# Rescheduling the mixer's block-sum DMA chain, the rstd job order and the layer-norm / spatial-gate step tables

A Trainium2 kernel in raw Bass, reviewed for correctness before it was run.

## The reference

~~~python
import jax, jax.numpy as jnp
from jax import lax
import numpy as np
D_MODEL = 1024
BATCH = 1
SEQ = 1024
DEPTH = 1
CHUNK = 64
N_MEM = 256
EPS = 1e-6
GLA_HEADS = 4
GLA_DK = 64
GLA_DV = 128
GLA_WIDTH = GLA_HEADS * GLA_DV
GLA_KW = GLA_HEADS * GLA_DK
GATE_RANK = 16
GATE_TAU = 16.0
SG_WIDTH = D_MODEL - GLA_WIDTH
SG_GROUPS = 4
SG_GROUP_CH = SG_WIDTH // SG_GROUPS
SG_BLOCK = 128
X_HEADS = 4
X_HEAD_DIM = D_MODEL // X_HEADS
D_FF = -(-8 * D_MODEL // (3 * 256)) * 256
OFF_Q = 0
OFF_K = OFF_Q + GLA_KW
OFF_V = OFF_K + GLA_KW
OFF_G = OFF_V + GLA_WIDTH
OFF_A = OFF_G + GLA_WIDTH
OFF_U = OFF_A + GATE_RANK
OFF_SV = OFF_U + SG_WIDTH
D_IN = OFF_SV + SG_WIDTH
kernel_name = "hybrid_gla_gmlp_memxattn_sandwich"
def rmsnorm(x, g):
    xf = x.astype(jnp.float32)
    y = xf * lax.rsqrt(jnp.mean(xf * xf, axis=-1, keepdims=True) + EPS)
    return (y * g.astype(jnp.float32)).astype(x.dtype)
def layernorm(x, g, b):
    xf = x.astype(jnp.float32)
    mu = jnp.mean(xf, axis=-1, keepdims=True)
    var = jnp.mean(jnp.square(xf - mu), axis=-1, keepdims=True)
    y = (xf - mu) * lax.rsqrt(var + EPS)
    return (y * g.astype(jnp.float32) + b.astype(jnp.float32)).astype(x.dtype)
def gla_mixer(q, k, v, g, a_lr, w_gate_up, b_gate, onorm):
    B, S, _ = q.shape
    nc = S // CHUNK
    qc = q.reshape(B, nc, CHUNK, GLA_HEADS, GLA_DK).astype(jnp.float32) * (GLA_DK ** -0.5)
    kc = k.reshape(B, nc, CHUNK, GLA_HEADS, GLA_DK).astype(jnp.float32)
    vc = v.reshape(B, nc, CHUNK, GLA_HEADS, GLA_DV).astype(jnp.float32)
    loga = jax.nn.log_sigmoid((a_lr @ w_gate_up + b_gate).astype(jnp.float32)) / GATE_TAU
    loga = loga.reshape(B, nc, CHUNK, GLA_HEADS, GLA_DK)
    cum = jnp.cumsum(loga, axis=2)
    cum_end = cum[:, :, -1:]
    k_dec = kc * jnp.exp(cum_end - cum)
    u_c = jnp.einsum('bnchk,bnchv->nbhkv', k_dec, vc)
    a_c = jnp.moveaxis(jnp.exp(cum_end[:, :, 0]), 1, 0)
    def step(state, inp):
        a, u = inp
        state = a[..., None] * state + u
        return state, state
    s0 = jnp.zeros((B, GLA_HEADS, GLA_DK, GLA_DV), jnp.float32)
    _, states = lax.scan(step, s0, (a_c, u_c))
    o = jnp.einsum('bnchk,nbhkv->bnchv', qc, states).reshape(B, S, GLA_HEADS, GLA_DV)
    o = o * lax.rsqrt(jnp.mean(o * o, axis=-1, keepdims=True) + EPS)
    o = o.reshape(B, S, GLA_WIDTH) * onorm.astype(jnp.float32)
    return (o * jax.nn.silu(g.astype(jnp.float32))).astype(q.dtype)
def spatial_gating_mixer(u, sv, ln_g, ln_b, w_s, b_s):
    B, S, _ = u.shape
    nb = S // SG_BLOCK
    u = jax.nn.gelu(u)
    sv = layernorm(jax.nn.gelu(sv), ln_g, ln_b)
    pos = jnp.arange(SG_BLOCK) // CHUNK
    mask = (pos[None, :] <= pos[:, None]).astype(w_s.dtype)
    svb = sv.reshape(B, nb, SG_BLOCK, SG_GROUPS, SG_GROUP_CH)
    z = jnp.einsum('gij,bnjgc->bnigc', w_s * mask, svb) + b_s.T[None, None, :, :, None]
    return u * z.reshape(B, S, SG_WIDTH)
def memory_cross_attention(xn, memn, w_xq, w_xkv, w_xo):
    B, S, _ = xn.shape
    q = (xn @ w_xq).reshape(B, S, X_HEADS, X_HEAD_DIM)
    kv = memn @ w_xkv
    k = kv[..., :D_MODEL].reshape(B, N_MEM, X_HEADS, X_HEAD_DIM)
    v = kv[..., D_MODEL:].reshape(B, N_MEM, X_HEADS, X_HEAD_DIM)
    s = jnp.einsum('bshd,bmhd->bhsm', q, k).astype(jnp.float32) * (X_HEAD_DIM ** -0.5)
    p = jax.nn.softmax(s, axis=-1).astype(v.dtype)
    o = jnp.einsum('bhsm,bmhd->bshd', p, v).reshape(B, S, D_MODEL)
    return o @ w_xo
def swiglu_ffn(xn, w_gu, w_down):
    h = xn @ w_gu
    return (jax.nn.silu(h[..., :D_FF]) * h[..., D_FF:]) @ w_down
def setup_inputs(seed: int = 0) -> dict:
    key = jax.random.key(seed)
    ks = jax.random.split(key, 24)
    L = DEPTH
    def w(k, shape, fan_in):
        return jax.random.normal(k, shape, jnp.float32) * (fan_in ** -0.5)
    def gain(k, shape):
        return 1.0 + 0.02 * jax.random.normal(k, shape, jnp.float32)
    def small(k, shape):
        return 0.02 * jax.random.normal(k, shape, jnp.float32)
    return {
        "x": jax.random.normal(ks[0], (BATCH, SEQ, D_MODEL), jnp.float32),
        "mem": jax.random.normal(ks[1], (BATCH, N_MEM, D_MODEL), jnp.float32),
        "norm_mix_pre": gain(ks[2], (L, D_MODEL)),
        "w_in": w(ks[3], (L, D_MODEL, D_IN), D_MODEL),
        "w_gate_up": w(ks[4], (L, GATE_RANK, GLA_KW), GATE_RANK),
        "b_gate": 0.5 + 0.1 * jax.random.normal(ks[5], (L, GLA_KW), jnp.float32),
        "gla_onorm": gain(ks[6], (L, GLA_WIDTH)),
        "sg_ln_g": gain(ks[7], (L, SG_WIDTH)),
        "sg_ln_b": small(ks[8], (L, SG_WIDTH)),
        "w_spatial": 0.5 * w(ks[9], (L, SG_GROUPS, SG_BLOCK, SG_BLOCK), SG_BLOCK),
        "b_spatial": gain(ks[10], (L, SG_GROUPS, SG_BLOCK)),
        "w_out": w(ks[11], (L, GLA_WIDTH + SG_WIDTH, D_MODEL), GLA_WIDTH + SG_WIDTH),
        "norm_mix_post": gain(ks[12], (L, D_MODEL)),
        "norm_x_pre": gain(ks[13], (L, D_MODEL)),
        "norm_mem": gain(ks[14], (L, D_MODEL)),
        "w_xq": w(ks[15], (L, D_MODEL, D_MODEL), D_MODEL),
        "w_xkv": w(ks[16], (L, D_MODEL, 2 * D_MODEL), D_MODEL),
        "w_xo": w(ks[17], (L, D_MODEL, D_MODEL), D_MODEL),
        "norm_x_post": gain(ks[18], (L, D_MODEL)),
        "norm_ffn_pre": gain(ks[19], (L, D_MODEL)),
        "w_ffn_gu": w(ks[20], (L, D_MODEL, 2 * D_FF), D_MODEL),
        "w_ffn_down": w(ks[21], (L, D_FF, D_MODEL), D_FF),
        "norm_ffn_post": gain(ks[22], (L, D_MODEL)),
    }
def reference(x, mem, norm_mix_pre, w_in, w_gate_up, b_gate, gla_onorm, sg_ln_g, sg_ln_b,
              w_spatial, b_spatial, w_out, norm_mix_post, norm_x_pre, norm_mem, w_xq, w_xkv,
              w_xo, norm_x_post, norm_ffn_pre, w_ffn_gu, w_ffn_down, norm_ffn_post):
    for l in range(DEPTH):
        xn = rmsnorm(x, norm_mix_pre[l])
        h = xn @ w_in[l]
        gla_out = gla_mixer(h[..., OFF_Q:OFF_K], h[..., OFF_K:OFF_V], h[..., OFF_V:OFF_G],
                            h[..., OFF_G:OFF_A], h[..., OFF_A:OFF_U],
                            w_gate_up[l], b_gate[l], gla_onorm[l])
        sg_out = spatial_gating_mixer(h[..., OFF_U:OFF_SV], h[..., OFF_SV:D_IN],
                                      sg_ln_g[l], sg_ln_b[l], w_spatial[l], b_spatial[l])
        mix = jnp.concatenate([gla_out, sg_out], axis=-1) @ w_out[l]
        x = x + rmsnorm(mix, norm_mix_post[l])
        xa = memory_cross_attention(rmsnorm(x, norm_x_pre[l]), rmsnorm(mem, norm_mem[l]),
                                    w_xq[l], w_xkv[l], w_xo[l])
        x = x + rmsnorm(xa, norm_x_post[l])
        f = swiglu_ffn(rmsnorm(x, norm_ffn_pre[l]), w_ffn_gu[l], w_ffn_down[l])
        x = x + rmsnorm(f, norm_ffn_post[l])
    return x
_drawn_inputs = setup_inputs
def setup_inputs(seed=0):
    import zlib
    import numpy as np
    out = dict(_drawn_inputs(seed))
    spreads = {}
    factors = {'gla_onorm': 5.458,
     'sg_ln_g': 8.0,
     'sg_ln_b': 8.0,
     'b_spatial': 5.197,
     'norm_mix_post': 3.613,
     'norm_x_pre': 4.205,
     'norm_mem': 2.992,
     'norm_x_post': 13.821,
     'norm_ffn_pre': 11.247,
     'norm_ffn_post': 22.961}
    for name, (base, spread) in spreads.items():
        noise = np.random.default_rng([zlib.crc32(name.encode()), seed]).standard_normal(out[name].shape)
        drawn = base * np.exp(spread * noise) if base else spread * noise
        out[name] = __import__('jax').numpy.asarray(drawn.astype(out[name].dtype))
    for name, factor in factors.items():
        out[name] = (out[name] * factor).astype(out[name].dtype)
    return out
~~~

## The kernel before

This version passed the check below.

Parts that the change does not touch are left out, as marked.

~~~python
from contextlib import ExitStack
import concourse.bass as bass
from concourse import mybir
F32 = mybir.dt.float32
F32R = mybir.dt.float32r
ACT = mybir.ActivationFunctionType
ALU = mybir.AluOpType
AX = mybir.AxisListType
P = 128
EPS = 1e-6
CHUNK = 64
HEADS = 4
DK, DV = 64, 128
RANK = 16
GATE_TAU = 16.0
MM_BANKS = 3
LAG = 3
RING = 8
def build(nc, x, x_t, mem, mem_t, w_in, w_a, w_gate_up, b_gate, sg_ln_g, sg_ln_b,
          w_spatial, w_out, norm_mix_post, w_xq, w_xkv,
          w_xo, norm_x_post, norm_ffn_pre, w_ffn_gu, w_ffn_down, norm_ffn_post, out):
    _, T, D = x.shape
    NM = mem.shape[1]
    KT, TT, MT = D // P, T // P, NM // P
    CW = 512
    GW = HEADS * DV
    KW = HEADS * DK
    DFF = w_ffn_down.shape[1]
    FT = DFF // P
    FP = FT // 2
    XD = D // HEADS
# ... lines 32 to 34 left out
    s_dram = nc.dram_tensor("score_weights", [8, P, 2 * CW], F32, kind="Internal").ap()
    o_dram = nc.dram_tensor("output_weights", [8, P, 2 * CW], F32, kind="Internal").ap()
    x_dram = nc.dram_tensor("residual", [TT, P, D], F32, kind="Internal").ap()
    h_dram = {name: nc.dram_tensor("hidden_" + name, [FP, P, CW], F32, kind="Internal").ap()
              for name in ("a11", "a12", "a21", "a22", "s1", "s2", "s3", "s4")}
    wd_dram = nc.dram_tensor("down_sums", [FP, P, 4, CW], F32, kind="Internal").ap()
    t_dram = [{name: nc.dram_tensor(f"block_{st}_{name}", [2, P, 2 * CW], F32, kind="Internal").ap()
               for name in ("t1", "t2", "t3", "t4")} for st in ("vg", "su")]
    CHUNKS = [("xk", 0), ("xk", 1), ("xq", 0), ("xq", 1), ("xv", 0), ("xv", 1), ("xo", 0), ("xo", 1),
              ("qk", 0), ("wo", 0), ("wo", 1),
              ("s", 0), ("s", 1), ("o", 0), ("o", 1)]
    CNO = {c: n for n, c in enumerate(CHUNKS)}
    SRC = {"xk": (w_xkv, 0), "xv": (w_xkv, 8), "xo": (w_xo, 0), "qk": (w_in, 0), "wo": (w_out, 0), "s": (s_dram, 0), "o": (o_dram, 0)}
    NPIECE = 4 * len(CHUNKS)
    NRAW, NRAW_DEEP, DEEP = 3, 7, 20
# ... lines 50 to 60 left out
    NSPLIT = splits(NPIECE - 1)
    WARM = 13
    SEQ = [("p1", 0), ("p2", 0), ("p1", 1), ("p2", 1)]
# ... lines 64 to 69 left out
    PNO = {p: n for n, p in enumerate(SEQ)}
    WD_LAG = 2
    NPROD = len(SEQ)
    T_OF = {"p5": 1, "p7": 2, "p6": 3, "p4": 4}
    DOWN = ["p1", "p2", "p6", "p5", "p7", "p3", "p4"]
    A_OF = {"p1": "a11", "p2": "a12", "p6": "s2", "p5": "s1", "p7": "s3", "p3": "s4", "p4": "a22"}
    B_OF = {"p5": 0, "p7": 1, "p4": 2, "p6": 3}
    PAIRS = len(DOWN) * FP
    def pair_in_ring(m):
        return m < PAIRS - FP
    ORDER = []
# ... lines 81 to 85 left out
    POS = {m: n for n, m in enumerate(ORDER)}
    STEPS = []
# ... lines 88 to 95 left out
            STEPS += [("o", h, t) for h in range(2) for t in range(4)]
            STEPS += [("o", h, t) for t in range(4, TT) for h in range(2)]
        elif name != "o":
            STEPS += [(name, b, t) for t in range(TT)]
    SNO = {s: n for n, s in enumerate(STEPS)}
    def chunk_of(s):
        if s[0] in ("vg", "su"):
            return None
        return CNO[("qk", 0)] if s[0] in ("q", "k") else CNO[(s[0], s[1])]
    FIRST = {chunk_of(s): n for n, s in reversed(list(enumerate(STEPS)))}
    LAST = {chunk_of(s): n for n, s in enumerate(STEPS)}
    BLOCKS = ["p1", "p2", "p6", "p5", "p3", "p7", "p4"]
    ONTO = ("p6", "p7", "p4")
    NB = 2 * len(BLOCKS)
    VG, SU = SNO["vg", 0, 0], SNO["su", 0, 0]
    def block_end(q):
        return SNO[("vg", "su")[q // NB], q % NB // 2, 3] + 1
    SUF_AT = {VG + t: t for t in range(TT)}
    KV_AT = dict(zip([VG + s for s in (9, 12, 15, 18, 26, 29, 32, 35)], range(TT)))
    O_AT = {n + 2: t for n, t in KV_AT.items()}
    GLA_AT = dict(zip([VG + s for s in (20, 21, 22, 23, 30, 33, 36, 39)], range(TT)))
    BN_AT = dict(zip([SU + s for s in (11, 12, 13, 14, 25, 26, 27, 28)], range(TT)))
    LN_AT = {n + 1: t for n, t in BN_AT.items()}
    SG_AT = dict(zip([SU + s for s in (18, 19, 20, 21, 27, 28, 29, 30)], range(TT)))
    MIX_AT = {n + (t < 4): t for n, t in SG_AT.items()}
    MIX_TR = [SU + s for s in (21, 23, 25, 26, 29, 30, 31, 32)]
    S_NO = {"s1": 0, "s2": 1, "s4": 2, "s3": 3}
    S_MAKE_AT = {SNO["k", 0, 0]: "s1", SNO["k", 0, 2]: "s2", VG + 2: "s4"}
    S_SPLIT_AT = {SNO["k", 0, 3]: "s1", VG + 4: "s2", VG + 5: "s4", VG + 10: "s3"}
    BLOCK_AT = {SNO["k", 0, 5]: 0, SNO["k", 0, 6]: 1}
    for q in range(2, 2 * NB):
        BLOCK_AT[block_end(q) - 6 + q % 2] = q
    def freed_by(s):
        if s[0] in ("vg", "su"):
            return None
        return "dve" if s[0] in ("xk", "xq", "xv", "q", "wo", "o") else "act"
    def free_count(n, who):
        return sum(freed_by(s) == who for s in STEPS[:n + 1])
    TR_AT = {n: [] for n in range(len(STEPS) + LAG)}
    for t in range(TT):
        TR_AT[MIX_TR[t]].append(("mix", t))
        TR_AT[SNO["wo", 1, t | 1] + LAG].append(("xn2", t))
        TR_AT[SNO["s", 1, t | 1] + LAG].append(("probs", t))
        TR_AT[SNO["o", 1, t | 1 if t < 4 else t] + LAG].append(("xn3", t))
    XT_AT = dict(zip((12, 15, 25, 26, 27, 28, 30, 32), (0, 1, 6, 7, 2, 3, 4, 5)))
    XT_NO = {k: n for n, k in enumerate(XT_AT.values())}
    XT_BEFORE = dict(zip((10, 12, 14, 16, 18, 20, 22, 24), XT_AT.values()))
    X_SQUARE = {24: (0,), 26: (1,), 48: (2,), 49: (3, 4), 50: (5, 6), 51: (7,)}
    TRS = [g for n in sorted(TR_AT) for g in TR_AT[n]]
    TRNO = {g: n for n, g in enumerate(TRS)}
    TR_PAIR = [0 if kind == "mix" else (i + 1) % 2 if kind == "xn3" else (n + 1) % 2 for n, (kind, i) in enumerate(TRS)]
    SPLIT_AT = {n: [] for n in range(len(STEPS))}
    for c, (name, b) in enumerate(CHUNKS):
        if c == 0:
            continue
        at = {("xq", 1): [("xq", 0, j) for j in (0, 2, 4, 6)],
              ("xv", 0): [("xq", 1, j) for j in (1, 2, 4, 5)]}.get((name, b))
        if (name, b) == ("o", 1):
            at = [("o", 0, j) for j in range(4)]
        if (name, b) == ("wo", 0):
            at = [("su", 4, 3), ("su", 5, 1), ("su", 5, 3), ("su", 6, 1)]
        if at is None:
            f, n = FIRST[c - 1], LAST[c - 1] - FIRST[c - 1] + 1
            at = [STEPS[f + (j * n) // 4] for j in range(4)]
        for j, s in enumerate(at):
            SPLIT_AT[SNO[s]].append(4 * c + j)
    JOBS = [("mem", 0), ("mem", 1)] + [("x", t) for t in range(TT)]
    JOBS += [("gla", t) for t in range(TT)] + [("ln", t) for t in range(TT)]
    for st in ("wo", "o"):
        for t in range(TT):
            JOBS += [(st + "_y", t), (st + "_x", t)]
    JOBS += [("ffn_y", t) for t in range(TT)]
    JNO = {j: n for n, j in enumerate(JOBS)}
    def squares(job):
        return sum(j[0] != "ln" for j in JOBS[:JNO[job] + 1])
    def stage_no(m):
        k = (m - 13) % 6
        return k if k < 3 or m < 16 else k + 3
    def stage_uses(no, m):
        return sum(stage_no(q) == no for q in range(m))
    XHS = [(n, t) for n in ("xn2", "xn3") for t in range(TT)]
    XHNO = {g: n for n, g in enumerate(XHS)}
    ctx = ExitStack()
    with ctx:
        base = (nc.sbuf_base + 63) // 64 * 64
        K = 1024
        at = {}
        pos = base
        for name, size in (("columns", 128), ("act_hi", 32 * K), ("act_lo", 32 * K), ("w_hi", 32 * K), ("w_lo", 32 * K),
# ... lines 185 to 217 left out
        b_raw = [place(f"b_raw{i}", [P, 2, CW], F32, o) for i, (_, o) in enumerate(b_at)]
        s_at = {"s1": at["w_lo"] + 16 * K, "s2": at["w_hi"] + 16 * K, "s3": at["w_hi"]}
        s_hi = {n: place(n + "_hi", [P, 4, CW], F32R, o)[:, :, :] for n, o in s_at.items()}
        s_lo = {n: place(n + "_lo", [P, 4, CW], F32R, o + 8 * K)[:, :, :] for n, o in s_at.items()}
        s_raw = {n: place(n + "_raw", [P, 4, CW], F32, o + 8 * K)[:, :, :] for n, o in s_at.items()}
        s_tmp = {n: place(n + "_tmp", [P, 4, CW], F32, s_at[n])[:, :, :] for n in ("s1", "s3")}
        s_hi["s4"], s_lo["s4"], s_raw["s4"] = act_hi[:, 0:4, CW:], act_lo[:, 0:4, CW:], xT_raw[:, 0:4, CW:]
        resid = place("resid", [P, TT, D], F32, at["resid"])
# ... lines 226 to 249 left out
        VECTORS = [("mem", KT), ("mix", KT), ("x", KT), ("gla", HEADS), ("bsp", HEADS)]
        NVEC = sum(w for _, w in VECTORS)
# ... lines 252 to 332 left out
        ps = ctx.enter_context(nc.psum_tensor("ps", [P, 8, CW], F32))
        Z, TR, U, O = 3, 4, 6, 7
        SUF = TR
        def suf_psum(t):
            return SUF if t < 4 else U
        def kv_psum(rows, c, pr):
            return ps[rows, (U, O)[c], pr * P:(pr + 1) * P]
        def o_psum(rows, h):
            return ps[rows, (U, O)[h % 2], (h // 2) * DV:(h // 2 + 1) * DV]
        def o_row(t, h):
# ... lines 343 to 357 left out
        XX, YY = (4, 5, 2, 3), (0, 1, 6, 7)
        def sem(name):
            return ctx.enter_context(nc.semaphore(name))
# ... lines 361 to 482 left out
        def slot_free(eng, p):
            name, b = CHUNKS[p // 4]
            if name == "wo":
                eng.wait_ge(mm_done, SNO["su", 6 if b else 3, 3] + 1)
            elif p // 4 >= 2:
                eng.wait_ge(mm_done, LAST[p // 4 - 2] + 1)
        block = ctx.enter_context(nc.Block())
        @block.sync
        def _(sp):
            xd = x[0].rearrange("(t p) d -> t p d", p=P)
            def piece(p):
# ... lines 494 to 496 left out
                if name == "wo":
                    sp.wait_ge(mm_done, SNO["su", 5 if b else 3, 3] + 1)
                if name == "xq":
                    sp.dma_start(raw_buf(p), w_xqT[(4 * b + j) * P:(4 * b + j + 1) * P, :].rearrange(
# ... lines 501 to 503 left out
                if name in ("s", "o") and j == 0 and b == 0:
                    for no in range(9):
                        n = stage_uses(no, 16 if name == "s" else 32)
                        if n:
                            sp.wait_ge(stored[no], 16 * n)
                sp.dma_start(raw_buf(p), w[first + 4 * b + j].rearrange(
                    "p (k n) -> p k n", k=2)).then_inc(raw_landed[raw_no(p)], 16)
            def xt_in(k):
                sp.dma_start(xT_raw[:, k, :], x_t[k]).then_inc(xt_landed[k], 16)
            def quarter(k, t):
                return x_t[4 * k:4 * k + 4, :, t * CW:(t + 1) * CW].rearrange("k p n -> p k n")
            def block_in(q):
                st, j, h = q // NB, q % NB // 2, q % 2
                v = (4, 12)[st]
                if q >= 4:
                    sp.wait_ge(mm_done, block_end(q - 4))
                name = BLOCKS[j]
                if name in ("p1", "p2", "p3"):
                    src = w_in[v + {"p1": 0, "p2": 2, "p3": 6}[name] + h]
                else:
                    t = {"p6": "t2", "p5": "t1", "p7": "t3", "p4": "t4"}[name]
                    sp.wait_ge(t_summed, 128 * st + {"t1": 64, "t3": 64, "t2": 96, "t4": 128}[t])
                    src = t_dram[st][t][h]
                sp.dma_start(b_raw[q % 4][:, :, :], src.rearrange("p (k n) -> p k n", k=2)).then_inc(b_landed[q % 4], 16)
            def mixer_blocks(first, end):
                for q in range(first, end):
                    if q == 0:
                        sp.wait_ge(mm_done, LAST[CNO[("xo", 1)]] + 1)
                        sp.dma_start(s_raw["s1"], quarter(0, 1)).then_inc(xt_landed[0], 16)
                        sp.dma_start(s_tmp["s1"], quarter(1, 1)).then_inc(xt_landed[0], 16)
                        sp.dma_start(s_raw["s2"], quarter(0, 0)).then_inc(xt_landed[1], 16)
                        sp.wait_ge(lo_split, splits(WO0 - 1))
                        for no in range(9):
                            sp.wait_ge(stored[no], 16 * stage_uses(no, 32))
                    if q == 2:
                        sp.wait_ge(mm_done, LAST[CNO[("qk", 0)]] + 1)
                        sp.dma_start(s_raw["s4"], quarter(1, 0)).then_inc(xt_landed[2], 16)
                    if q == 4:
                        sp.dma_start(s_raw["s3"], quarter(0, 0)).then_inc(xt_landed[3], 16)
                        sp.dma_start(s_tmp["s3"], quarter(0, 1)).then_inc(xt_landed[3], 16)
                        sp.wait_ge(z_done, TT)
                        sp.dma_start(gain_ln[:, 0:GW], sg_ln_g[0:1, :].broadcast_to([P, GW])).then_inc(gains_landed, 16)
                        sp.dma_start(gain_ln[:, GW:D], sg_ln_b[0:1, :].broadcast_to([P, GW])).then_inc(gains_landed, 16)
# ... lines 547 to 554 left out
            for p in range(2, NPIECE):
# ... lines 556 to 558 left out
                if p == 32:
                    sp.wait_ge(mm_done, SNO["xv", 1, 3] + 1)
                    sp.dma_start(raw_a[:, :, :], w_a.rearrange("p (k n) -> p k n", k=KT)).then_inc(part_landed, 16)
                    sp.wait_ge(free_dve, free_count(SNO["xq", 1, 7], "dve"))
                    sp.dma_start(wsT[:, :, :], w_spatial).then_inc(ws_landed, 16)
                if p == WO0 - 1:
# ... lines 565 to 666 left out
        def _(pool):
# ... lines 668 to 687 left out
            def rstd_of(job):
                kind, t = job
                if kind == "ln":
                    pool.wait_ge(bn_ready, t + 1)
                    v, n = mv[:, t % 2, 1:2], 1
                    link(pool.tensor_scalar(var[:, 0:1], v, EPS, None, ALU.add))
                else:
                    pool.wait_ge(squared, squares(job))
                    s = squares(job) - 1
                    if kind == "gla":
                        n = 4
                        link(pool.tensor_scalar(var[:, 0:4], ss[:, s % 2, 0:4], x_eps[:, t:t + 1], None, ALU.add))
                    else:
                        n = 1
# ... lines 702 to 705 left out
                        link(pool.tensor_scalar(var[:, 0:1], ss[:, s % 2, 0:1], other, EPS,
                                                ALU.add, ALU.add))
                j = JNO[job]
                dst = rstd[:, j % 4, 0:n]
# ... lines 710 to 717 left out
            def store(n):
                o, r = divmod(n, 16)
                b, r = divmod(r, 8)
                if o:
                    pool.wait_ge(free_act, free_count(SNO["xo", b, r], "act"))
                else:
                    pool.wait_ge(free_dve, free_count(SNO["xq", b, r], "dve"))
                pool.dma_start((o_dram if o else s_dram)[4 * b + r // 2][:, r % 2 * CW:(r % 2 + 1) * CW],
                               stage_of(n)).then_inc(stored[stage_no(n)], 16)
            rstd_of(("mem", 0))
            rstd_of(("mem", 1))
            for r, src in ((0, w_gate_up[0]), (CHUNK, b_gate[0:1, :])):
                pool.dma_start(wg[r:r + src.shape[0], :], src).then_inc(small_landed, 16)
            at_step = {SNO["xo" if n >= 16 else "xq", n % 16 // 8, n % 8]: n for n in range(32)}
            for n in range(len(STEPS)):
                for t in X_SQUARE.get(n, ()):
                    rstd_of(("x", t))
                if n in at_step:
                    store(at_step[n])
            for no in range(9):
                pool.wait_ge(stored[no], 16 * stage_uses(no, 32))
            pool.memset(a_rows[:, :, :], 0.0).then_inc(consts, 1)
            pool.wait_ge(consts, 5)
            pool.memset(a_rows[:, :, CHUNK:CHUNK + 1], 1.0).then_inc(consts, 1)
            pool.wait_ge(consts, 6)
            pool.wait_ge(squared, squares(("x", 7)))
            pool.memset(state[:, 1, 1, :, :], 0.0).then_inc(consts, 1)
            pool.wait_ge(consts, 7)
            def rows(ap):
                return ap.rearrange("j p n -> p j n")
            def block_sum(st, r):
                t, v = t_dram[st], (4, 12)[st]
                b11, b21, b12, b22 = (w_in[v + o:v + o + 2] for o in (0, 2, 4, 6))
                pool.wait_ge(t_summed, 128 * st + (0, 32, 64, 80, 96, 112)[r])
                for dst, src, add in ([("t1", b11, False), ("t3", b22, False)], [("t1", b12, True), ("t3", b12, True)],
                                      [("t2", t["t1"], False)], [("t2", b22, True)],
                                      [("t4", t["t2"], False)], [("t4", b21, True)])[r]:
                    if add:
                        pool.dma_start(rows(t[dst]), rows(src), accum_op=ALU.add).then_inc(t_summed, 16)
                    else:
                        pool.dma_start(rows(t[dst]), rows(src)).then_inc(t_summed, 16)
            for r in range(6):
                block_sum(0, r)
            pool.wait_ge(xt_landed[3], 48)
            pool.tensor_tensor(out=s_raw["s3"], in0=s_raw["s3"], in1=s_tmp["s3"],
                               op=ALU.subtract).then_inc(s3_made, 1)
            for job in JOBS[10:JNO["ffn_y", 0]]:
                kind, t = job
                if kind == "gla" and t >= 4:
                    pool.wait_ge(gla_ready, t - 3)
                if kind == "ln":
                    pool.wait_ge(gla_ready if t < 4 else ln_ready, t + 5 if t < 4 else t - 3)
                rstd_of(job)
                if kind == "gla" and t < 6:
                    block_sum(1, t)
            for i in range(FT):
                u2, p5 = u2b[i % 2], p5b[i % 3]
                if i < FP:
                    pool.wait_ge(h0_done, i + 1)
                    pool.dma_start(h_dram["a11"][i], u2).then_inc(u2_stored[i % 2], 16)
                    pool.wait_ge(h1_done, i + 1)
                    pool.dma_start(h_dram["a21"][i], p5).then_inc(p5_stored[i % 3], 16)
                    continue
                k = i - FP
                pool.wait_ge(u2_stored[k % 2], U2_0[k % 2] + 16 * (k // 2 + 1))
                pool.wait_ge(p5_stored[k % 3], P5_0[k % 3] + 16 * (k // 3 + 1))
                if k:
                    pool.wait_ge(r_stored, 32 * k)
                    pool.wait_ge(s_stored, 32 * k)
                pool.dma_start(r11, h_dram["a11"][k]).then_inc(r_landed, 16)
                pool.dma_start(r21, h_dram["a21"][k]).then_inc(r_landed, 16)
                pool.wait_ge(r_landed, 32 * (k + 1))
                link(pool.tensor_tensor(out=r11, in0=r11, in1=r21, op=ALU.subtract))
                pool.dma_start(h_dram["s3"][k], r11).then_inc(r_stored, 16)
                pool.wait_ge(h0_done, i + 1)
                pool.dma_start(h_dram["a12"][k], u2).then_inc(u2_stored[i % 2], 16)
                pool.wait_ge(h1_done, i + 1)
                pool.dma_start(h_dram["a22"][k], p5).then_inc(p5_stored[i % 3], 16)
                pool.tensor_tensor(out=r21, in0=r21, in1=p5, op=ALU.add).then_inc(pool_sums, 1)
                pool.tensor_tensor(out=s2b, in0=p5, in1=r11, op=ALU.subtract).then_inc(pool_sums, 1)
                pool.wait_ge(pool_sums, 3 * k + 2)
                pool.dma_start(h_dram["s1"][k], r21).then_inc(r_stored, 16)
                pool.dma_start(h_dram["s2"][k], s2b).then_inc(s_stored, 16)
                pool.tensor_tensor(out=s4b, in0=u2, in1=s2b, op=ALU.subtract).then_inc(pool_sums, 1)
                pool.wait_ge(pool_sums, 3 * k + 3)
                pool.dma_start(h_dram["s4"][k], s4b).then_inc(s_stored, 16)
            pool.wait_ge(s_stored, 32 * FP)
            pool.wait_ge(r_stored, 32 * FP)
# ... lines 806 to 811 left out
        def _(act):
# ... lines 813 to 819 left out
            JUNK = ps[:, Z, :]
            def square(job, parts, junk=JUNK):
                s = squares(job) - 1
                if s >= 2:
                    prev = [j for j in JOBS if j[0] != "ln"][s - 2]
                    act.wait_ge(rstd_ready, JNO[prev] + 1)
                sc = DV ** -0.5 if len(parts) == 4 else D ** -0.5
# ... lines 827 to 841 left out
            def tr_evac(g):
# ... lines 843 to 868 left out
                for b in range(2):
                    nc.scalar.activation(tr_target(g, b, True), tr_bank(g, b), ACT.Copy).then_inc(tr_hi, 1)
            def split(p):
                landed(act, p)
# ... lines 873 to 880 left out
            def evac(n):
# ... lines 882 to 886 left out
                elif kind == "xo":
# ... lines 888 to 891 left out
                    if m == 16:
                        act.wait_ge(mm_done, SNO["xv", 1, 3] + 1)
                    nc.scalar.activation(stage_of(m), bank(n), ACT.Copy,
                                         scale=mem_rstd[:, t % MT:t % MT + 1]).then_inc(free_act, 1)
# ... lines 896 to 933 left out
            def block_evac(n, st, name, i):
# ... lines 935 to 948 left out
                elif name == "p6":
                    act.wait_ge(gla_ready if st else kdec_ready, i + 1)
                    nc.scalar.activation(resid[:, i, cs], ps[:, i, :], ACT.Copy, scale=lo).then_inc(xx_act, 1)
                elif name == "p5":
                    act.wait_ge(gla_ready if st else kdec_ready, 5 + i)
                    nc.scalar.activation(resid[:, 4 + i, cs], rolling(i), ACT.Copy, scale=up).then_inc(rl_act, 1)
                else:
# ... lines 956 to 982 left out
            def readout(t):
# ... lines 984 to 990 left out
                square(("gla", t), [o_row(t, h) for h in range(HEADS)], spare[:, :])
            def block_split(q):
                act.wait_ge(b_landed[q % 4], 16 * (q // 4 + 1))
                if q >= 4:
                    act.wait_ge(mm_done, block_end(q - 4))
# ... lines 996 to 1028 left out
            def pair_in(n):
# ... lines 1030 to 1035 left out
                else:
                    act.wait_ge(prod, NPROD + m - 3)
                nc.scalar.activation(pair_at(m, True), pairs[n % 4], ACT.Copy).then_inc(ring_hi, 2)
            def sum1_in(t):
                act.wait_ge(s1_sum, t - 3)
# ... lines 1041 to 1098 left out
            for h in range(2):
                act.wait_ge(mem_landed[h], 16)
                for k in ((0, 1), (4, 5, 6, 7))[h]:
                    nc.scalar.activation(memT_hi[:, k, :], mem_raw(k), ACT.Copy,
                                         scale=pre["mem"][:, k:k + 1]).then_inc(mem_hi, 1)
                split(h)
            for t in range(MT):
                act.dma_start(tok[:, t, :], memd[t]).then_inc(tok_landed[t], 16)
            split(2)
            split(3)
            for n in range(len(STEPS)):
                kv = n > 0 and STEPS[n - 1][0] in ("xk", "xv")
                new = n > 0 and STEPS[n - 1][:2] in (("wo", 1), ("o", 1))
                if kv or new:
                    evac(n - 1)
                for g in TR_AT[n]:
                    tr_evac(g)
                if n > 0 and not kv and not new:
                    evac(n - 1)
                if n > 1 and STEPS[n - 2][0] in ("vg", "su"):
                    block_finish(int(STEPS[n - 2][0] == "su"), BLOCKS[STEPS[n - 2][1]], STEPS[n - 2][2])
                if n in SUF_AT:
                    suffix(SUF_AT[n])
                if n in O_AT:
                    readout(O_AT[n])
                if n in BLOCK_AT:
                    block_split(BLOCK_AT[n])
                if n == SNO["q", 0, 3]:
                    s1_scale()
                if n in S_SPLIT_AT:
                    s_split(S_SPLIT_AT[n])
                for p in SPLIT_AT[n]:
                    split(p)
                if n == SNO["o", 1, 0]:
                    nc.scalar.preload_act_table_set("silu_and_others")
                if n == len(STEPS) - 1:
                    ring_in(0)
                    ring_in(1)
                if n in XT_AT:
                    xt_split(XT_AT[n])
                if n == 3:
                    in_square(("mem", 0))
                    in_square(("mem", 1))
                for t in X_SQUARE.get(n, ()):
                    in_square(("x", t))
                if new:
                    new_tile(STEPS[n - 1][0], STEPS[n - 1][2])
                for kind, t in TR_AT[n]:
# ... lines 1147 to 1204 left out
        def _(dve):
# ... lines 1206 to 1210 left out
            def xh(g):
# ... lines 1212 to 1220 left out
                if kind == "xn3":
# ... lines 1222 to 1224 left out
                    return
                nc.vector.tensor_scalar(tok[:, t % 2, :], src, r, None, ALU.mult).then_inc(xh_ready, 1)
            def tr_evac(g):
                n = TRNO[g]
                if g[0] == "xn3":
# ... lines 1230 to 1244 left out
                    dve.wait_ge(x_back[t], 32)
                    nc.vector.tensor_tensor(b[:, 0:4, :], b[:, 0:4, :], both[:, 4:8, :], ALU.add).then_inc(s1_sum, 1)
                    nc.vector.tensor_tensor(a[:, 0:4, :], a[:, 0:4, :], both[:, 0:4, :],
                                            ALU.subtract).then_inc(dve_own, 1)
# ... lines 1249 to 1266 left out
                for b in range(2):
                    dve.wait_ge(tr_hi, 2 * n + b + 1)
                    nc.vector.tensor_tensor(tr_target(g, b, False), tr_bank(g, b),
                                            tr_target(g, b, True).bitcast(F32), ALU.subtract).then_inc(tr_lo, 1)
            def split(p):
                dve.wait_ge(hi_split, splits(p))
# ... lines 1273 to 1373 left out
            def block_add(n, st, name, i):
# ... lines 1375 to 1379 left out
                if name == "p2":
                    dve.wait_ge(xx_act, 12 * st + i + 1)
                    v = half[:, i, :]
                    nc.vector.scalar_tensor_tensor(out=v, in0=rolling(i), scalar=lo, in1=v,
                                                   op0=ALU.mult, op1=ALU.add).then_inc(rl_dve, 1)
                    return
                if name == "p7":
# ... lines 1387 to 1399 left out
                nc.vector.scalar_tensor_tensor(out=v, in0=rolling(i), scalar=lo, in1=v,
                                               op0=ALU.mult, op1=ALU.add).then_inc(rl_dve, 1)
            def decayed_keys(t):
                dve.wait_ge(suf_read, t + 1)
                dve.wait_ge(free_act, free_count(SNO["k", 0, t], "act"))
                kk = resid[:, t, CW:CW + KW]
                nc.vector.tensor_tensor(kk, kk, resid[:, t, KW:2 * KW], ALU.mult).then_inc(kdec_ready, 1)
            def gated(t):
                dve.wait_ge(rstd_ready, JNO["gla", t] + 1)
                dve.wait_ge(g_ready, t + 1)
                r = rstd[:, JNO["gla", t] % 4, :]
                for h in range(HEADS):
# ... lines 1412 to 1415 left out
                    if h < HEADS - 1:
                        ins.then_inc(dve_own, 1)
                        own[0] += 1
                ins.then_inc(gla_ready, 1)
            def moments(t):
                if t < 4:
# ... lines 1422 to 1426 left out
            def layer_norm(t):
                hv = half[:, t, :]
                dve.wait_ge(bn_ready, t + 1)
                dve.wait_ge(rstd_ready, JNO["ln", t] + 1)
                link(nc.vector.tensor_scalar(hv, hv, mv[:, t % 2, 0:1], rstd[:, JNO["ln", t] % 4, 0:1],
                                             ALU.subtract, ALU.mult))
                dve.wait_ge(gains_landed, 32)
                link(nc.vector.tensor_tensor(hv, hv, gain_ln[:, 0:GW], ALU.mult))
                nc.vector.tensor_tensor(hv, hv, gain_ln[:, GW:D], ALU.add).then_inc(ln_ready, 1)
            def mixed(t):
                dve.wait_ge(u_ready, t + 1)
# ... lines 1438 to 1446 left out
                ins.then_inc(mix_ready, 1)
            def block_split(q):
                dve.wait_ge(b_hi_done, q + 1)
                nc.vector.tensor_tensor(b_lo[q % 4][:, :, :], b_raw[q % 4][:, :, :], b_hi[q % 4][:, :, :].bitcast(F32),
# ... lines 1451 to 1532 left out
            def gu_sum2(i):
                dve.wait_ge(t_done[i % 2], 4 * (i // 2) + 1)
                nc.vector.tensor_tensor(t2[i % 2][:, :], gate_up(i, 1), gate_up(i, 2), ALU.subtract).then_inc(t_done[i % 2], 1)
            def gu_sum4(i):
                dve.wait_ge(t_done[i % 2], 4 * (i // 2) + 3)
                nc.vector.tensor_tensor(gate_up(i, 3), gate_up(i, 3), t2[i % 2][:, :], ALU.subtract).then_inc(t_done[i % 2], 1)
            def gu_add(n):
                kind, i = SEQ[n]
                if kind == "p2":
                    dve.wait_ge(prod, n + 1)
                    dve.wait_ge(p1_done, i + 1)
                    nc.vector.tensor_tensor(p1b[i % 2], ps[:, z_bank(i), :], p1b[i % 2], ALU.add).then_inc(g0_done, 1)
                elif kind == "p3":
                    dve.wait_ge(prod, n + 1)
                    dve.wait_ge(u2_done, i + 1)
                    u = u2b[i % 2]
                    nc.vector.tensor_tensor(u, ps[:, y_bank(i), :], u, ALU.add).then_inc(up0_done, 1)
                    dve.wait_ge(up0_done, i + 1)
                    dve.wait_ge(silu0_done, i + 1)
                    nc.vector.tensor_tensor(u, u, p1b[i % 2], ALU.mult).then_inc(h0_done, 1)
                elif kind == "p7":
                    dve.wait_ge(prod, n + 1)
                    dve.wait_ge(p5_done, i + 1)
                    nc.vector.tensor_tensor(p5b[i % 3], ps[:, x_bank(i), :], p5b[i % 3], ALU.add).then_inc(up1_done, 1)
                elif kind == "p4":
                    dve.wait_ge(up1_done, i + 1)
# ... lines 1559 to 1570 left out
            def dn_add(kind):
                dve.wait_ge(prod, NPROD + FP * (DOWN.index(kind) + 1))
                before, banks, c = {"p2": ("p1", YY, c11), "p7": ("p5", XX, c22), "p3": ("p6", YY, c12)}[kind]
                for h in range(2):
                    b = banks[2 * h]
                    dve.wait_ge(c_part[before], h + 1)
                    nc.vector.tensor_tensor(c[h], ps[:, b:b + 2, :], c[h], ALU.add).then_inc(c_part[kind], 1)
            def xt_split(k):
                dve.wait_ge(xt_hi, XT_NO[k] + 1)
# ... lines 1580 to 1596 left out
            for n in range(len(STEPS)):
# ... lines 1598 to 1636 left out
                if n == 5:
                    dve.wait_ge(consts, 1)
                    dve.wait_ge(rstd_ready, JNO["mem", 1] + 1)
                    for t in range(MT):
                        nc.vector.tensor_scalar(mem_cols[:, t, :], ident[:, :], 0.0, mem_rstd[:, t:t + 1],
                                                ALU.mult, ALU.add).then_inc(mem_cols_ready, 1)
                if n == 8:
                    dve.wait_ge(mem_rows_turned, 1)
# ... lines 1645 to 1652 left out
                if STEPS[n] == ("q", 0, 2):
                    dve.wait_ge(part_landed, 16)
                    dve.wait_ge(mm_done, SNO["q", 0, 1] + 1)
                    link(nc.vector.tensor_copy(wa_hi, raw_a[:, :, :]))
                    nc.vector.tensor_tensor(wa_lo, raw_a[:, :, :], wa_hi.bitcast(F32),
# ... lines 1658 to 1704 left out
            def final(t):
# ... lines 1706 to 1718 left out
                for part, src in ((1, two), (0, dst)) if h else ((0, dst), (1, two)):
                    dve.wait_ge(scaled_done, 2 * t + 2 if h == 0 else t + 9 - part)
                    cs = slice(part * CW, (part + 1) * CW)
                    nc.vector.scalar_tensor_tensor(out=resid[:, t, cs], in0=src, scalar=r, in1=resid[:, t, cs],
                                                   op0=ALU.mult, op1=ALU.add).then_inc(final_ready, 1)
            for m in range(PAIRS):
                kind = DOWN[m // FP]
# ... lines 1726 to 1741 left out
        def _(pe):
            def three(out_, lhs, rhs, first, last, onto=False):
                (lh, ll), (rh, rl) = lhs, rhs
                nc.tensor.matmul(out_, lh, rh, start=first, stop=False, skip_group_check=onto)
                nc.tensor.matmul(out_, lh, rl, start=False, stop=False, skip_group_check=onto)
                return nc.tensor.matmul(out_, ll, rh, start=False, stop=last, skip_group_check=onto)
            def transposes(g):
# ... lines 1749 to 1757 left out
                elif kind == "mix":
                    if i == 0:
                        pe.wait_ge(rl_dve, 24)
                    pe.wait_ge(mix_ready, i + 1)
                    pe.wait_ge(gla_ready, i + 1)
                elif kind == "probs":
                    pe.wait_ge(probs_ready, TT + i + 1)
# ... lines 1765 to 1791 left out
            def gate(t):
# ... lines 1793 to 1798 left out
                nc.tensor.matmul(z_psum(t), aT[:, t * P:(t + 1) * P], wg[:, :],
                                 start=True, stop=True).then_inc(z_done, 1)
            pe.wait_ge(consts, 1)
            for _ in range(WARM):
# ... lines 1803 to 1867 left out
            def spatial(t):
# ... lines 1869 to 1871 left out
                elif t >= 2:
                    pe.wait_ge(mix_ready, t - 1)
                pe.wait_ge(ln_ready, t + 1)
                for h in range(HEADS):
                    ins = nc.tensor.matmul(sg_psum(t, h), wsT[:, h, :],
# ... lines 1877 to 1919 left out
            for n, (kind, b, t) in enumerate(STEPS):
# ... lines 1921 to 1955 left out
                elif kind == "xq":
                    if t == 0:
                        pe.wait_ge(lo_split, splits(4 * c + 3))
                        pe.wait_ge(free_dve, free_count(SNO["xk", b, 3], "dve"))
                    qv = [w[:, s, :, :].rearrange("p k n -> p (k n)").rearrange("p (f d) -> p f d", f=4)
                          for w in (w_hi, w_lo)]
# ... lines 1962 to 1968 left out
                elif kind == "xo":
                    h, m = divmod(t, MT)
                    if m == 0 and b == 0:
                        pe.wait_ge(free_dve, free_count(SNO["xv", h // 2, 2 * (h % 2) + 1], "dve"))
                    for f in range(2):
                        k = 2 * h + f
# ... lines 1975 to 2086 left out
_INS = ["x", "x_t", "mem", "mem_t", "w_in", "w_a", "w_gate_up", "b_gate", "sg_ln_g", "sg_ln_b",
        "w_spatial", "w_out", "norm_mix_post", "w_xq", "w_xkv",
        "w_xo", "norm_x_post", "norm_ffn_pre", "w_ffn_gu", "w_ffn_down", "norm_ffn_post"]
def kernel(**inputs):
# ... lines 2091 to 2110 left out
    for name in _INS:
# ... lines 2112 to 2119 left out
        args.append(nc.dram_tensor(f"in_{name}", a.shape, _mybir.dt.from_np(a.dtype), kind="ExternalInput").ap())
    shape = inputs["x"].shape
    args.append(nc.dram_tensor("out_y", shape, _mybir.dt.float32, kind="ExternalOutput").ap())
# ... lines 2123 to 2126 left out
~~~

## The change

The change spreads the DRAM block sums of the two mixer stages over the Pool queue as eight single-DMA links per stage, so that each sum is ready just before its block is loaded. Stage 0 starts before the Pool memsets, and the later links of stage 1 are paced by `b_landed`. The first layer-norm job moves ahead of the last GLA job so that layer norm can start earlier. The spatial gating and mix transposes of the second token half move one step later, and ScalarE splits weight blocks before the suffix and readout work of the same step.

~~~diff
--- before.py
+++ after.py
@@ -113,16 +113,16 @@
     SUF_AT = {VG + t: t for t in range(TT)}
     KV_AT = dict(zip([VG + s for s in (9, 12, 15, 18, 26, 29, 32, 35)], range(TT)))
     O_AT = {n + 2: t for n, t in KV_AT.items()}
     GLA_AT = dict(zip([VG + s for s in (20, 21, 22, 23, 30, 33, 36, 39)], range(TT)))
-    BN_AT = dict(zip([SU + s for s in (11, 12, 13, 14, 25, 26, 27, 28)], range(TT)))
+    BN_AT = dict(zip([SU + s for s in (8, 10, 12, 14, 25, 26, 27, 28)], range(TT)))
     LN_AT = {n + 1: t for n, t in BN_AT.items()}
-    SG_AT = dict(zip([SU + s for s in (18, 19, 20, 21, 27, 28, 29, 30)], range(TT)))
+    SG_AT = dict(zip([SU + s for s in (18, 19, 20, 21, 28, 29, 30, 31)], range(TT)))
     MIX_AT = {n + (t < 4): t for n, t in SG_AT.items()}
-    MIX_TR = [SU + s for s in (21, 23, 25, 26, 29, 30, 31, 32)]
+    MIX_TR = [SU + s for s in (21, 23, 25, 26, 30, 31, 32, 33)]
     S_NO = {"s1": 0, "s2": 1, "s4": 2, "s3": 3}
     S_MAKE_AT = {SNO["k", 0, 0]: "s1", SNO["k", 0, 2]: "s2", VG + 2: "s4"}
-    S_SPLIT_AT = {SNO["k", 0, 3]: "s1", VG + 4: "s2", VG + 5: "s4", VG + 10: "s3"}
+    S_SPLIT_AT = {SNO["k", 0, 3]: "s1", VG + 4: "s2", VG + 5: "s4", VG + 13: "s3"}
     BLOCK_AT = {SNO["k", 0, 5]: 0, SNO["k", 0, 6]: 1}
     for q in range(2, 2 * NB):
         BLOCK_AT[block_end(q) - 6 + q % 2] = q
     def freed_by(s):
@@ -159,9 +159,9 @@
             at = [STEPS[f + (j * n) // 4] for j in range(4)]
         for j, s in enumerate(at):
             SPLIT_AT[SNO[s]].append(4 * c + j)
     JOBS = [("mem", 0), ("mem", 1)] + [("x", t) for t in range(TT)]
-    JOBS += [("gla", t) for t in range(TT)] + [("ln", t) for t in range(TT)]
+    JOBS += [("gla", t) for t in range(TT - 1)] + [("ln", 0), ("gla", TT - 1)] + [("ln", t) for t in range(1, TT)]
     for st in ("wo", "o"):
         for t in range(TT):
             JOBS += [(st + "_y", t), (st + "_x", t)]
     JOBS += [("ffn_y", t) for t in range(TT)]
@@ -521,9 +521,9 @@
                 if name in ("p1", "p2", "p3"):
                     src = w_in[v + {"p1": 0, "p2": 2, "p3": 6}[name] + h]
                 else:
                     t = {"p6": "t2", "p5": "t1", "p7": "t3", "p4": "t4"}[name]
-                    sp.wait_ge(t_summed, 128 * st + {"t1": 64, "t3": 64, "t2": 96, "t4": 128}[t])
+                    sp.wait_ge(t_summed, 128 * st + {"t1": 48, "t2": 80, "t3": 96, "t4": 128}[t])
                     src = t_dram[st][t][h]
                 sp.dma_start(b_raw[q % 4][:, :, :], src.rearrange("p (k n) -> p k n", k=2)).then_inc(b_landed[q % 4], 16)
             def mixer_blocks(first, end):
                 for q in range(first, end):
@@ -735,42 +735,51 @@
                 if n in at_step:
                     store(at_step[n])
             for no in range(9):
                 pool.wait_ge(stored[no], 16 * stage_uses(no, 32))
+            def rows(ap):
+                return ap.rearrange("j p n -> p j n")
+            def block_sum(st, r):
+                t, v = t_dram[st], (4, 12)[st]
+                b11, b21, b12, b22 = (w_in[v + o:v + o + 2] for o in (0, 2, 4, 6))
+                dst, src, add = (("t1", b11, False), ("t3", b22, False), ("t1", b12, True), ("t2", t["t1"], False),
+                                 ("t2", b22, True), ("t3", b12, True), ("t4", t["t2"], False), ("t4", b21, True))[r]
+                if r > 1:
+                    pool.wait_ge(t_summed, 128 * st + 16 * r)
+                if add:
+                    pool.dma_start(rows(t[dst]), rows(src), accum_op=ALU.add).then_inc(t_summed, 16)
+                else:
+                    pool.dma_start(rows(t[dst]), rows(src)).then_inc(t_summed, 16)
+            block_sum(0, 0)
+            block_sum(0, 1)
             pool.memset(a_rows[:, :, :], 0.0).then_inc(consts, 1)
             pool.wait_ge(consts, 5)
             pool.memset(a_rows[:, :, CHUNK:CHUNK + 1], 1.0).then_inc(consts, 1)
             pool.wait_ge(consts, 6)
             pool.wait_ge(squared, squares(("x", 7)))
             pool.memset(state[:, 1, 1, :, :], 0.0).then_inc(consts, 1)
             pool.wait_ge(consts, 7)
-            def rows(ap):
-                return ap.rearrange("j p n -> p j n")
-            def block_sum(st, r):
-                t, v = t_dram[st], (4, 12)[st]
-                b11, b21, b12, b22 = (w_in[v + o:v + o + 2] for o in (0, 2, 4, 6))
-                pool.wait_ge(t_summed, 128 * st + (0, 32, 64, 80, 96, 112)[r])
-                for dst, src, add in ([("t1", b11, False), ("t3", b22, False)], [("t1", b12, True), ("t3", b12, True)],
-                                      [("t2", t["t1"], False)], [("t2", b22, True)],
-                                      [("t4", t["t2"], False)], [("t4", b21, True)])[r]:
-                    if add:
-                        pool.dma_start(rows(t[dst]), rows(src), accum_op=ALU.add).then_inc(t_summed, 16)
-                    else:
-                        pool.dma_start(rows(t[dst]), rows(src)).then_inc(t_summed, 16)
-            for r in range(6):
+            for r in range(2, 6):
                 block_sum(0, r)
             pool.wait_ge(xt_landed[3], 48)
             pool.tensor_tensor(out=s_raw["s3"], in0=s_raw["s3"], in1=s_tmp["s3"],
                                op=ALU.subtract).then_inc(s3_made, 1)
+            for r in range(6, 8):
+                block_sum(0, r)
+            for r in range(3):
+                block_sum(1, r)
             for job in JOBS[10:JNO["ffn_y", 0]]:
                 kind, t = job
                 if kind == "gla" and t >= 4:
-                    pool.wait_ge(gla_ready, t - 3)
-                if kind == "ln":
-                    pool.wait_ge(gla_ready if t < 4 else ln_ready, t + 5 if t < 4 else t - 3)
+                    pool.wait_ge(gla_ready, (t - 3) if t < TT - 1 else 5)
+                elif kind == "ln" and t in (0, 1, 2, 4):
+                    pool.wait_ge(gla_ready, {0: 4, 1: 6, 2: 7, 4: TT}[t])
+                elif kind == "ln":
+                    pool.wait_ge(ln_ready, {3: 1, 5: 2, 6: 3, 7: 4}[t])
                 rstd_of(job)
-                if kind == "gla" and t < 6:
-                    block_sum(1, t)
+                for r, q in {0: ((3, 9),), 2: ((4, 11),), 3: ((5, 13), (6, 15)), 4: ((7, 17),)}.get(t, ()) if kind == "gla" else ():
+                    pool.wait_ge(b_landed[q % 4], 16 * (q // 4 + 1))
+                    block_sum(1, r)
             for i in range(FT):
                 u2, p5 = u2b[i % 2], p5b[i % 3]
                 if i < FP:
                     pool.wait_ge(h0_done, i + 1)
@@ -1116,14 +1125,14 @@
                 if n > 0 and not kv and not new:
                     evac(n - 1)
                 if n > 1 and STEPS[n - 2][0] in ("vg", "su"):
                     block_finish(int(STEPS[n - 2][0] == "su"), BLOCKS[STEPS[n - 2][1]], STEPS[n - 2][2])
+                if n in BLOCK_AT:
+                    block_split(BLOCK_AT[n])
                 if n in SUF_AT:
                     suffix(SUF_AT[n])
                 if n in O_AT:
                     readout(O_AT[n])
-                if n in BLOCK_AT:
-                    block_split(BLOCK_AT[n])
                 if n == SNO["q", 0, 3]:
                     s1_scale()
                 if n in S_SPLIT_AT:
                     s_split(S_SPLIT_AT[n])
~~~

## The check

The check is the build for the chip, then a run in the instruction-level simulator with its race detector on. The run must end, and the outputs must be finite and agree with the reference within bounds. The ways it can end:

A. it passes
B. a data race: two accesses to the same memory (SBUF, PSUM or DRAM) that nothing orders, a PSUM bank conflict among them
C. a semaphore race: a wait that different increments can meet, or an increment or clear that is not ordered with a wait and can change what the wait sees
D. deadlock or hang: instructions wait on each other for ever, whether the build finds the cycle, the simulator stops, or the run times out
E. NaN or inf turns up in an output or on the way
F. wrong values: finite, but they differ from the reference by more than the check allows
G. a read of memory that was never written or still holds another tile's data, or an access out of bounds
H. the build refuses the kernel: no space, an operand or instruction that the hardware rules do not allow, or a check of the builder such as low-precision accumulation
I. the chip stops the program with an error

## The review, before the run

**rstd ring (`rstd[:, j % 4]`).** The new job numbers are gla0..6 = 10..16, ln0 = 17, gla7 = 18 and ln1..7 = 19..25. From gla4 on, each job must wait for the reader of job j-4.
- gla4..6 wait for `gla_ready` 1..3, which covers gla0..2.
- ln0 waits for 4 (gla3), and gla7 waits for 5 (gla4).
- ln1 waits for 6 (gla5), ln2 for 7 (gla6), and ln4 for 8 (gla7).
- ln3, ln5, ln6 and ln7 wait for `ln_ready` 1, 2, 3, 4, which covers ln0..ln3.

All are right. `squares(job)` skips ln jobs, so the `ss` slots do not move. `square` takes its wait from `JNO[prev]`, which follows the new order.

**Deadlock through the new order.** Pool holds gla7 behind `bn_ready >= 1`, which comes from `moments(0)` at SU+8. `gated(7)` is at SU+11, so nothing before SU+8 needs it. `layer_norm(0)` at SU+9 needs `rstd_ready >= 18`, which no longer depends on readout 7. No cycle appears.

**Pool waiting on `b_landed`.** q = 9, 11, 13, 15, 17 need `mm_done` at VG+12, 16, 20, 24, 28 through `block_end(q - 4)`. The jobs held behind them are gla1, gla3, gla4 and gla5. Their readers are `gated` at VG+21, 23, 30 and 33, and `square` from VG+20 on. All come later. Each `b_landed` slot is refilled only after its block was consumed, so its counts are unambiguous.

**ScalarE order.** `block_split(q)` now precedes `suffix` and `readout` of the same step. It waits for the load of q and for `block_end(q - 4)`, both from earlier PE steps. For q = 18 at SU+6, the load needs `t_summed >= 208`, which is link 4, issued after gla2. This looks safe, though some SP and PE waits are not shown.

**Step tables.** Mix transposes at SU+30..33 still precede `wo` steps SU+32..35. `mixed(t)` keeps its lead of at least two steps over its transpose. Moments at SU+8, 10, 12, 14 follow the p2 finishes at SU+6..9, and `mv[:, t % 2]` is reused more loosely than before. s3 is split at VG+13 and first used at VG+20.

**t_summed, stage 0.** Links 2..7 wait for `16 * r`, so each starts only when all earlier links have landed. The loads wait for 48 (t1), 80 (t2), 96 (t3) and 128 (t4). The first three cannot be met by the wrong DMA, because the next link is not issued below that value.

**t_summed, the stage boundary.** This place deserves the least trust. The old `block_sum(1, 0)` waited for `128 * st + 0` = 128. The new code has `if r > 1:` before the wait, so links 0 and 1 of stage 1 wait for nothing. Pool runs `block_sum(0, 7)`, which accumulates `b21` into t4, and then at once issues `block_sum(1, 0)` and `block_sum(1, 1)`.

The count is 112 when link (0,7) starts. Three DMAs worth 16 each are then in flight on one semaphore. SP's `sp.wait_ge(t_summed, 128 * st + {...,"t4": 128}[t])` with st = 0 is met by any one of them. If (1,0) lands first, the count is 128 while t4 is still being accumulated, and SP loads `t_dram[0]["t4"]` too early for q = 12.

Pool's next wait is 160 in `block_sum(1, 2)`, which comes too late to protect SP. The Trainium skill's DMA page says DMAs from one queue may finish out of order, and that in-flight DMAs sharing a semaphore can satisfy a wait meant for one of them. The rest of the kernel respects this, with separate `tok_landed[t]`, `raw_landed[...]`, `stored[no]` and `u2_stored[i % 2]`. Nothing orders (1,0) after SP's wait. The run may still see the intended order and give finite, correct values, so the race detector has to catch it, as an ambiguous wait or as a DRAM race on t4.

Shapes, dtypes and numerics are unchanged; the sums have the same operands.

Chances: A 17%, B 14%, C 60%, D 4%, E 1%, F 2%, G 1%, H 1%, I 0%.

Forecast: C

## The result

The version failed with a semaphore race.

~~~text
SemaphoreRace: SP (I-272) waits for semaphore $190 t_summed >= 128, which can be met by Pool (I-1140) (incremented it to 112), Pool (I-1142) (incremented it to 128) and also by Pool (I-1140) (incremented it to 112), Pool (I-1142) (incremented it to 128), Pool (I-1143) (incremented it to 144), Pool (I-1144) (incremented it to 160), Pool (I-1146) (incremented it to 176), Pool (I-1154) (incremented it to 192), Pool (I-1167) (incremented it to 208): on hardware the wait may pass after either.
~~~

## The repair

A later version passed the same check. Against the failing version:

~~~diff
--- before.py
+++ after.py
@@ -737,20 +737,20 @@
             for no in range(9):
                 pool.wait_ge(stored[no], 16 * stage_uses(no, 32))
             def rows(ap):
                 return ap.rearrange("j p n -> p j n")
             def block_sum(st, r):
                 t, v = t_dram[st], (4, 12)[st]
                 b11, b21, b12, b22 = (w_in[v + o:v + o + 2] for o in (0, 2, 4, 6))
                 dst, src, add = (("t1", b11, False), ("t3", b22, False), ("t1", b12, True), ("t2", t["t1"], False),
                                  ("t2", b22, True), ("t3", b12, True), ("t4", t["t2"], False), ("t4", b21, True))[r]
-                if r > 1:
-                    pool.wait_ge(t_summed, 128 * st + 16 * r)
+                if st or r > 1:
+                    pool.wait_ge(t_summed, 128 * st + 16 * (r if r > 1 else 0))
                 if add:
                     pool.dma_start(rows(t[dst]), rows(src), accum_op=ALU.add).then_inc(t_summed, 16)
                 else:
                     pool.dma_start(rows(t[dst]), rows(src)).then_inc(t_summed, 16)
             block_sum(0, 0)
             block_sum(0, 1)
             pool.memset(a_rows[:, :, :], 0.0).then_inc(consts, 1)
             pool.wait_ge(consts, 5)
             pool.memset(a_rows[:, :, CHUNK:CHUNK + 1], 1.0).then_inc(consts, 1)
~~~

## Why

The fault lies where stage 0 of the block sums ends and stage 1 begins. In the failing version `block_sum` waits only under `if r > 1:`, with `pool.wait_ge(t_summed, 128 * st + 16 * r)`. For stage 0 the guard is harmless: links 0 and 1 open the chain with the count at 0. For stage 1 it drops the wait for 128. The version before had that wait, because its first round waited for `128 * st + (0, 32, 64, 80, 96, 112)[r]`, which is 128 at `st = 1`, `r = 0`.

The new Pool code runs `for r in range(6, 8): block_sum(0, r)` and then at once `for r in range(3): block_sum(1, r)`. Each link adds 16.
- Link (0,6) takes the count to 112.
- Link (0,7) waits for 112 and then accumulates `b21` into `t4`.
- Links (1,0) and (1,1) are issued behind it with no wait.
- Link (1,2) waits for 128 + 32 = 160.

So (0,7), (1,0) and (1,1) are all in flight from 112 upwards, and SP's wait for `t_dram[0]["t4"]` is `128 * 0 + 128` = 128. Any one of the three can carry the count from 112 to 128.

The message fits this count. I-1140 brings 112 and is link (0,6). I-1142 brings 128 and is (0,7). I-1143 and I-1144 bring 144 and 160 and are (1,0) and (1,1). I-1146 brings 176 and is (1,2). The missing numbers 1141 and 1145 fit the waits of (0,7) and (1,2), and no number is missing before I-1143.

The list ends at 208, which the code also explains. Links (1,3) and (1,4) wait for `b_landed` of q = 9 and q = 11, which SP loads before the wait at q = 12, so they are not held behind that wait. Link (1,5) waits for q = 13, which SP loads after it. The tool's first set stops at (0,7); the second fits the later increments that may also have arrived by then.

The repair changes two lines: `if st or r > 1:` and `pool.wait_ge(t_summed, 128 * st + 16 * (r if r > 1 else 0))`. Links (1,0) and (1,1) now wait for 128. Only (0,7) can take the count from 112 to 128, since it waits for 112 and nothing else on this semaphore is in flight then. SP's wait for 128 again means that `t4` is complete. This is a cure, because it adds the missing order. It does not merely quiet the check.

Two links in flight at the head of a stage remain allowed and sound. They write different sums, `t1` and `t3`, and the next wait, 32 or 160, asks for the total of both.

The repair leaves alone the new step tables, the job order with `("ln", 0)` before the last GLA job, the earlier `block_split`, the Pool waits on `b_landed` and the thresholds 48, 80, 96 and 128. The later version passed with all of them in place, so they did not cause the failure.

The waits for q = 12 and for q = 13 both ask for 128. The counts in the message rise in the order of issue; they show no run in which another link landed first, nor whether any value would have come out wrong.

## On a chip

Yes, it could do harm. The Trainium skill's page on DMA bandwidth and descriptors says that each of the 16 engines posts its own increment, that DMAs of one queue are not ordered in completion, and that two in-flight DMAs on one semaphore were seen to let a wait pass before the data had landed. SP could then load `t4` without all of `b21` added, giving wrong values with no error; this kernel was not run on a chip.

## The review in hindsight

The review was right, in both the place and the letter. The deciding step was the comparison of the old and new wait at the stage boundary: "The new code has `if r > 1:` before the wait, so links 0 and 1 of stage 1 wait for nothing." It then put numbers to it, a count of 112 with three DMAs of 16 in flight, and set them against SP's wait for 128.

Its account is narrower than the code in one way: it names only q = 12, while q = 13 has the same wait for 128. Its count of rivals for the step to 128, (1,0) and (1,1), is right, since (1,2) waits for 160; the tool's list of increments runs further, up to 208. The `b_landed` pairs in the new Pool loop, (3, 9) and (4, 11) against (5, 13), show why the list reaches that far.

It also left some chance for a plain DRAM race on `t4`. That is the data side of the same fault; the tool reported the ambiguous wait.

## What to carry to other kernels

When a chain of DMAs on one counting semaphore is re-cut into rounds or stages, list for each waited value every DMA that can be in flight just below it. If the value can be reached while a DMA whose data the wait guards has not landed, the wait does not cover that data. A guard that skips the wait for the first links must be checked at every stage, because a base such as `128 * st` is zero only in the first. Where two DMAs in flight share the semaphore, check that the next wait asks for the total of both, that no other wait falls in between, and that no third increment can stand in for one of them.
